# Two network blocks with attention, Fourier and convolution mixers plus feed-forwards

A Trainium2 kernel in Tile, and a series of changes to it. Each change is traced through the code, then its result is given.

Activations stay in SBUF with features on the 128 partitions: `h` is `[P, KT, L2]`, eight feature tiles by 272 positions, and the six parts mixer_ab, mlp, mixer_c, mlp, block2_mix and block2_ffn run in turn. Weights arrive through nc.sync in `raw` tiles with three slots; ScalarE rounds each into an F32R high part and VectorE takes the low remainder, and TensorE multiplies from both. Products collect in PSUM, in four rotating `mm` banks and four `aux_` banks, and are evacuated by post generators whose yields interleave the work of several steps. Each part opens its own tile pool and closes it when its last post is traced. The framework records reads and writes per tile and inserts the semaphores that order engines and DMAs; a slot passes on only after every accessor of its earlier tile.

## The inputs

The reference program's inputs, by name, type and shape:

~~~text
x: float32 [1, 256, 1024]
g_mix: float32 [2, 1024]
g_ffn: float32 [2, 1024]
w_in_ab: float32 [1, 1024, 3672]
gq_a: float32 [1, 128]
gk_a: float32 [1, 128]
w_gate_up: float32 [1, 16, 256]
b_gate: float32 [1, 256]
g_gla: float32 [1, 128]
w_out_ab: float32 [1, 1024, 1024]
w_in_c: float32 [1, 1024, 3072]
gq_c: float32 [1, 128]
gk_c: float32 [1, 128]
w_out_c: float32 [1, 1024, 1024]
w_up: float32 [2, 1024, 4096]
w_down: float32 [2, 4096, 1024]
meta_tokens_2: float32 [16, 1024]
g_mix_pre_2: float32 [1, 1024]
w_in_2: float32 [1, 1024, 4096]
b_gates_2: float32 [1, 2048]
w_fourier_2: float32 [1, 512, 1024]
conv_w_mix_2: float32 [1, 3, 512]
conv_b_mix_2: float32 [1, 512]
w_conv_out_2: float32 [1, 512, 1024]
w_out_2: float32 [1, 1024, 1024]
g_mix_post_2: float32 [1, 1024]
g_ffn_pre_2: float32 [1, 1024]
w_up_2: float32 [1, 1024, 5632]
conv_w_ffn_2: float32 [1, 3, 5632]
conv_b_ffn_2: float32 [1, 5632]
w_down_2: float32 [1, 2816, 1024]
g_ffn_post_2: float32 [1, 1024]
~~~

## The kernel

This version passes the check below. Parts that the changes do not touch are left out, as marked.

~~~python
import math
from contextlib import ExitStack
import numpy as np
import concourse.bass as bass
import concourse.tile as tile
from concourse import mybir
from concourse._compat import with_exitstack
F32 = mybir.dt.float32
F32R = mybir.dt.float32r
I32 = mybir.dt.int32
AF = mybir.ActivationFunctionType
ALU = mybir.AluOpType
PSUM = bass.MemoryType.PSUM
P = 128
D = 1024
T = 256
KT = D // P
META = 16
L2 = META + T
T0 = META - 2
NF = L2 // 2 + 1
NU = L2 - T0
FF1 = 4096
FF2 = 2816
NF2 = FF2 // P
EPS = 1e-6
NEG = -3.0e38
RATE_AB = 3.5
ORDER = ('qa', 'ka', 'og', 'qk', 'va', 'vb')
BIG = 1.0e30
C_SM, C_IQ, C_QB, C_KB, C_VB, C_QA, C_KA, C_VA, C_OG, C_END = (
    0, 128, 640, 896, 1152, 1664, 2176, 2688, 3200, 3712)
_PAR = {}
# ... lines 34 to 44 left out
N_PAR = _layout_par()
_CST = {}
GLA_LEVELS = (1, 2, 4, 8, 16, 32, 64)
def _constants():
    cols = []
    def put(name, a):
        _CST[name] = (sum(c.shape[1] for c in cols), a.shape[1])
        cols.append(np.ascontiguousarray(a, dtype=np.float32))
    i = np.arange(P)
    s, t = i[:, None], i[None, :]
    pos = np.arange(T, dtype=np.float32)
    def rope(rot, period):
        half = rot // 2
        inv = np.power(np.float32(500000.0), -np.arange(half, dtype=np.float32) * np.float32(2.0) / np.float32(rot)).astype(np.float32)
        ang = (pos[:, None] * inv[None, :]).astype(np.float32).astype(np.float64)
        c, sn = np.ones((P, T)), np.zeros((P, T))
        for p in range(P):
            r = p % period
            if r < half:
                c[p], sn[p] = np.cos(ang[:, r]), -np.sin(ang[:, r])
            elif r < rot:
                c[p], sn[p] = np.cos(ang[:, r - half]), np.sin(ang[:, r - half])
        return c, sn
    c, sn = rope(16, 32)
    put("cosI", c)
    put("sinI", sn)
    put("dup", (s == (t % 64)).astype(np.float32))
    sel = np.zeros((P, 8))
    for j in range(8):
        sel[64 + j, j] = 1.0
    put("sel", sel)
    c, sn = rope(32, 32)
    put("cosA", c)
    put("sinA", sn)
    put("ident", (s == t).astype(np.float32))
    for lv in GLA_LEVELS:
        m = (s // (2 * lv) == t // (2 * lv)) & (s % (2 * lv) < lv) & (t % (2 * lv) >= lv)
        m = m.reshape(P, P // (2 * lv), 2, lv)[:, :, 1, :].reshape(P, 64)
        put(f"g{lv}", np.concatenate([m, m], axis=1).astype(np.float32))
    put("ntri", -(s >= t).astype(np.float32))
    put("strict", (s < t).astype(np.float32))
    n = np.arange(P, dtype=np.int64)
    ang = 2.0 * np.pi * ((n[:, None] * n[None, :]) % P) / P
    nrm = 1.0 / np.sqrt(float(P) * L2)
    put("ccsc", np.concatenate([np.cos(ang) * nrm, np.sin(ang) * nrm], axis=1))
    n = np.arange(L2, dtype=np.int64)
    ang = 2.0 * np.pi * ((n[:NF, None] * n[None, T0:]) % L2) / L2
    for name, full in (("cl", np.cos(ang)), ("sl", -np.sin(ang))):
        full = full.astype(np.float32)
        high = ((full.view(np.uint32) + np.uint32(1 << 11)) & np.uint32(0xFFFFF000)).view(np.float32)
        pad = np.zeros((2, 2, P, NU), np.float32)
        for part, a in enumerate((high, full - high)):
            pad[part, 0], pad[part, 1, :NF - P] = a[:P], a[P:]
        put(name, pad.transpose(2, 0, 1, 3).reshape(P, 4 * NU))
    return np.ascontiguousarray(np.concatenate(cols, axis=1))
CST = _constants()
N_CST0 = _CST["cosA"][0]
N_CST1 = _CST["ntri"][0]
O_CST2 = _CST["ccsc"][0]
N_CST2 = CST.shape[1] - O_CST2
class Step:
    def __init__(self, chunk, sel, mm, post=None, flush=False, need=(), gens=(), before=None, after=None, tiles=0,
                 soon=False):
        self.chunk, self.sel, self.mm, self.post = chunk, sel, mm, post
        self.flush, self.need, self.gens, self.before = flush, need, gens, before
        self.after, self.tiles, self.soon, self.w = after, tiles, soon, None
@with_exitstack
def tile_two_blocks(ctx, tc, A, out, upto=None):
    nc = tc.nc
    ctx.enter_context(tc.manual_schedule())
    V, S, PE, G = nc.vector, nc.scalar, nc.tensor, nc.gpsimd
    base = ctx.enter_context(tc.tile_pool(name="base", bufs=1))
    rawp = ctx.enter_context(tc.tile_pool(name="raw", bufs=3))
    splp = ctx.enter_context(tc.tile_pool(name="spl", bufs=1))
    psum = ctx.enter_context(tc.tile_pool(name="psum", bufs=1, space=PSUM))
    turns = {"ax": 0, "bx": 0}
    def bank(tag):
        if tag in turns:
            turns[tag] ^= 1
            tag = ("ba" if tag == "ax" else "dc")[turns[tag]]
        return psum.tile([P, 512], F32, name="aux_" + tag, tag="aux_" + tag, bufs=1)
    def mmbank():
        return psum.tile([P, 512], F32, name="mm", tag="mm", bufs=4)
# ... lines 128 to 141 left out
    def drain(names):
        for n in names:
            while n not in done:
                q = next(q for q in queues if any(x[0] == n for x in queues[q]))
                advance(q)
    chunks = []
    class Chunk:
        def __init__(self, parts):
            self.parts, self.t = parts, None
            self.index = len(chunks)
            chunks.append(self)
        def load(self):
            if self.t is None:
                self.t = rawp.tile([P, 4096], F32, name="raw")
                for view, src in self.parts:
                    nc.sync.dma_start(view(self.t), src)
    def wchunk(w, k0, kt, c0, n, split=1):
        def part(j):
            a, b = j * kt // split, (j + 1) * kt // split
            src = w[(k0 + a) * P:(k0 + b) * P, c0:c0 + n].rearrange("(k p) n -> p k n", p=P)
            return (lambda t: t[:, a * n:b * n].rearrange("p (k n) -> p k n", n=n), src)
        return Chunk([part(j) for j in range(split)])
    def load_ahead(st):
        i = st.chunk.index
        for c in chunks[i:i + 3]:
            c.load()
    def alloc(st):
# ... lines 169 to 171 left out
        hi = splp.tile([P, 1024], F32R, name="whi", bufs=4)
        lo = splp.tile([P, 1024], F32R, name="wlo", bufs=3)
        wh = hi[:, :a * b].rearrange("p (a b) -> p a b", b=b)
        wl = lo[:, :a * b].rearrange("p (a b) -> p a b", b=b)
        st.w = (wh, wl, src)
    def pre_hi(st, part=slice(None)):
        if st.w is None:
            alloc(st)
        wh, wl, src = st.w
        S.activation(wh[:, part], src[:, part], AF.Copy)
    def pre_lo(st, part=slice(None)):
        wh, wl, src = st.w
        V.tensor_tensor(wl[:, part], src[:, part], wh[:, part].bitcast(F32), op=ALU.subtract)
# ... lines 185 to 188 left out
        def start(st):
            for q, name, g in st.gens:
                queues[q].append((name, g()))
# ... lines 192 to 250 left out
    par = base.tile([P, N_PAR], F32, name="par")
    def pcol(name, j=0):
        c = _PAR[name] + j
        return par[:, c:c + 1]
    h = base.tile([P, KT, L2], F32, name="h")
    hx = h[:, :, META:]
    xh = base.tile([P, KT, L2], F32R, name="xh")
    xl = base.tile([P, KT, L2], F32R, name="xl")
    ones = base.tile([P, P], F32, name="ones")
    epsc = base.tile([P, 1], F32, name="epsc")
    onec = base.tile([P, 1], F32, name="onec")
    sqacc = base.tile([P, L2], F32, name="sqacc")
# ... lines 263 to 267 left out
    def load_x(j):
        nc.sync.dma_start(hx[:, 2 * j:2 * j + 2, :], A["xT"][:, 2 * j:2 * j + 2, :])
    def split_x(dst_h, dst_l, src):
        V.tensor_copy(dst_h, src)
        V.tensor_tensor(dst_l, src, dst_h.bitcast(F32), op=ALU.subtract)
    work = ctx.enter_context(tc.tile_pool(name="work", bufs=1))
    def square(j, src, n):
# ... lines 275 to 277 left out
        sq = work.tile([P, L2], F32, name="sq", tag="sq", bufs=2)
        S.activation(sq[:, :n], src, AF.Square)
        return sq
    def add_square(sq, n):
        if sq is not None:
            G.tensor_tensor(sqacc[:, :n], sqacc[:, :n], sq[:, :n], op=ALU.add)
# ... lines 284 to 309 left out
    def rstd_after(n, natural=False, place=None):
        def after():
            box["r"] = stats(n, natural, place=place)
        return after
    def stats(n, natural=False, last=None, place=None):
        w = n + 2 if natural else n
        ps = place() if place else mmbank()
        PE.matmul(ps[:, :n], ones, sqacc[:, :n], start=True, stop=last is None)
        if last is not None:
            PE.matmul(ps[:, :n], ones, last[:, :n], start=False, stop=True)
        if natural:
            for tt in range(2):
                PE.matmul(ps[:, n + tt:n + tt + 1], sqacc[:, tt * P:(tt + 1) * P], ones[:, 0:1],
                          start=False, stop=True, skip_group_check=True)
        v = work.tile([P, L2], F32, name="st_v", tag="st_v")
        y = work.tile([P, L2], F32, name="st_y", tag="st_y")
        r = work.tile([P, L2], F32, name="rstd", tag="rstd", bufs=2)
        v, y, r = v[:, :w], y[:, :w], r[:, :w]
        S.activation(y, ps[:, :w], AF.Ln, scale=1.0 / D, bias=epsc)
        S.activation(y, y, AF.Exp, scale=-0.5)
        V.tensor_scalar(v, ps[:, :w], -0.5 / D, -0.5 * EPS, op0=ALU.mult, op1=ALU.add)
        V.tensor_tensor(v, v, y, op=ALU.mult)
        V.tensor_tensor(v, v, y, op=ALU.mult)
        V.scalar_tensor_tensor(r, v, 1.5, y, op0=ALU.add, op1=ALU.mult)
        return r
    def head_rstd(ps, w, width, tag, bufs=1):
        r = width.tile([P, 512], F32, name=tag, tag=tag, bufs=bufs)
        S.activation(r[:, :w], ps[:, :w], AF.Ln, scale=1.0 / P, bias=epsc)
        S.activation(r[:, :w], r[:, :w], AF.Exp, scale=-0.5)
        return r
# ... lines 340 to 347 left out
    def xmov(n):
        return (lambda k: xh[:, k, :n]), (lambda k: xl[:, k, :n])
# ... lines 350 to 358 left out
    def as_gen(f):
        g = f() if f else None
        if g is not None:
            yield from g
    def begin(f=None):
        def before():
            box["tiles"] = 0
            if f:
                f()
        return before
    def first_steps(ch, place, mov, post, before, after, soon=False):
        for q in range(4):
# ... lines 371 to 376 left out
            steps.append(Step(ch, lambda t, q=q: t.rearrange("p (k n) -> p k n", n=512)[:, 2 * q:2 * q + 2, :], mm,
                              **(dict(post=post, flush=True, before=begin(before), after=after) if q == 3
                                 else dict(tiles=2 * q + 2, soon=soon and q == 0))))
    def two(t):
        return t.rearrange("p (m n) -> p m n", m=2)
    def bc(a, m):
        return a[:, None, :].to_broadcast([P, m, a.shape[1]])
    def mstep(ch, col, place, kcnt, mov, **kw):
        def sel(t):
            return t[:, :kcnt[0] * kcnt[1]].rearrange("p (k n) -> p k n", n=kcnt[1])[:, :, col:col + P]
        def mm(wh, wl):
            mmT(place(), wh, wl, mov[0], mov[1], True, True, skip=True)
        steps.append(Step(ch, sel, mm, **kw))
    def mixer_ab():
        w = A["w_ab"]
        es = ExitStack()
        pool = es.enter_context(tc.tile_pool(name="ab", bufs=1))
        cst = pool.tile([P, N_CST1], F32, name="cst")
        def const(name, lo=0, n=None):
            o, wd = _CST[name]
            return cst[:, o + lo:o + lo + (n or wd - lo)]
        wgu = pool.tile([P, 256], F32, name="wgu")
        def tl(name, shape, dt=F32, bufs=1):
            return pool.tile(shape, dt, name=name, tag=name, bufs=bufs)
        sm = tl("sm", [P, T])
        ikt = tl("ikt", [P, T])
        iqa = pool.tile([P, 4, T], F32, name="iqt", tag="iqpt")
# ... lines 404 to 420 left out
        def tmp(name, bufs):
            return pool.tile([P, 512], F32, name=name, tag=name, bufs=bufs)
        def late_loads():
            chunks[1].load()
            nc.sync.dma_start(cst[:, :N_CST0], A["cst"][:, :N_CST0])
            nc.sync.dma_start(wgu, A["wgu"])
        def later_loads():
            nc.sync.dma_start(cst[:, N_CST0:], A["cst"][:, N_CST0:N_CST1])
            nc.sync.dma_start(h[:, :, 0:META], A["metaT"])
# ... lines 430 to 432 left out
        def rope(x, sh, mask, name):
            p, m = x.shape[0], x.shape[1]
            def table(nm):
                return const(nm + name)[:p, None, :].to_broadcast([p, m, T])
            V.stream_shuffle(sh, x, mask)
# ... lines 438 to 445 left out
            def place():
                if j == 0:
                    b[key] = mmbank()
                return b[key][:, j * T:(j + 1) * T]
            return place
        def ev(dst, key, m=2):
            V.tensor_tensor(dst, two(b[key])[:, :m, :], bc(box["r"][:, :T], m), op=ALU.mult)
        def first_mm(wh, wl):
            mmT(half("sm", 0)(), wh, wl, X256[0], X256[1], True, True, skip=True)
        def second():
            box["r"] = stats(T, natural=True)
            box["rate"] = RATE_AB
        def sm_post():
            yield
            ev(sm[:, None, :], "sm", 1)
# ... lines 461 to 463 left out
        for j in range(4):
            kw = {}
            if j % 2:
                def post(j=j):
                    ev(iqt[j // 2], f"iq{j // 2}")
# ... lines 469 to 473 left out
            mstep(c_iq[j // 2], (j % 2) * P, half(f"iq{j // 2}", j % 2), (8, 256), X256, **kw)
        def heads(nm, ch, dsts, gn):
            for j in range(4):
                kw = {}
                if j % 2:
                    def post(j=j):
                        ev(dsts[j // 2], f"{nm}{j // 2}")
# ... lines 481 to 511 left out
                def post():
                    for tt in range(2):
                        S.activation(dst[:, tt, :], b[key][tt], AF.Copy, scale=box["r"][:, T + tt:T + tt + 1])
                    done.add("ev_" + key)
# ... lines 516 to 521 left out
                    def post(j=j):
                        ev(og[j // 2], f"og{j // 2}")
# ... lines 524 to 564 left out
        def g_idx():
            def logits(rnd):
# ... lines 567 to 573 left out
                return bk
            def relu(bk):
                rl = []
                for e in range(2):
# ... lines 578 to 580 left out
                return rl
            def gather(rnd, rl):
                n, x = (T, 1) if rnd < 2 else (P, 0)
                for c in range(512 // n):
# ... lines 585 to 611 left out
        def g_topk():
            V.memset(score[1][0:64, 192:256], NEG)
            V.memset(score[0][0:64, 64:128], NEG)
            for r in range(8):
                src = score if r == 0 else pen
                m8 = [pool.tile([P, 8], F32, name="m8", tag="m8", bufs=4) for _ in range(2)]
# ... lines 618 to 651 left out
        def g_dsa():
            while "topk" not in done:
                yield
            pt = pool.tile([P, 4, 3, P], F32, name="pt", tag="iqpt")
            sc = P ** -0.5
            def chain(rnd):
# ... lines 658 to 670 left out
                mx = pool.tile([P, 16], F32, name="mx", tag="mx", bufs=3)
# ... lines 672 to 704 left out
            for pr in range(2):
                ps = bank("ax")
                for j in range(2):
# ... lines 708 to 710 left out
                    PE.matmul(ps[:, j * T + P:(j + 1) * T], va[:, 1, hd * P:(hd + 1) * P], pt[:, hd, 2, :],
                              start=False, stop=True, skip_group_check=True)
                pss.append(ps)
            yield
            for pr in range(2):
                S.activation(oh[:, 2 * pr:2 * pr + 2, :], two(pss[pr]), AF.Copy)
            yield
            for pr in range(2):
                V.tensor_tensor(ol[:, 2 * pr:2 * pr + 2, :], two(pss[pr]), oh[:, 2 * pr:2 * pr + 2, :].bitcast(F32),
                                op=ALU.subtract)
            yield 1.3
        def g_gate():
            yield
            ps = bank("bx")
            for j in range(2):
                PE.matmul(ps[:, j * T:(j + 1) * T], wgu[:, j * P:(j + 1) * P], sm, start=j == 0, stop=True,
                          skip_group_check=True)
            yield
            ab, mn = tmp("gd", 3), tmp("gx", 1)
            for j in range(2):
                S.activation(ab[:, j * T:(j + 1) * T], ps[:, j * T:(j + 1) * T], AF.Abs, bias=pcol("b_gate", j))
                V.tensor_scalar(mn[:, j * T:(j + 1) * T], ps[:, j * T:(j + 1) * T], pcol("b_gate", j), 0.0,
                                op0=ALU.add, op1=ALU.min)
            S.activation(ab, ab, AF.Exp, scale=-1.0)
            S.activation(ab, ab, AF.Ln, bias=onec)
            yield 0.7
            V.tensor_tensor(mn, mn, ab, op=ALU.subtract)
            for j in range(2):
                V.tensor_tensor_scan(bcum[:, j, :], onec.to_broadcast([P, T]), mn[:, j * T:(j + 1) * T], 0.0,
                                     op0=ALU.mult, op1=ALU.add)
            yield 1.3
        def g_gla():
            av = attd.rearrange("p (a e) t -> p e a t", e=2)
            def diagonal():
                bk = [bank("bx"), bank("bx")]
                for a in range(2):
                    for blk in range(2):
                        for e in range(2):
                            r = slice(64 * e, 64 * e + 64)
                            PE.matmul(bk[e][:, (2 * a + blk) * P:(2 * a + blk + 1) * P], kb[r, a, blk * P:(blk + 1) * P],
                                      qb[r, a, blk * P:(blk + 1) * P], start=(a == 0 and blk == 0), stop=True,
                                      skip_group_check=True)
                yield
                for e in range(2):
                    V.tensor_tensor(av[:, e].rearrange("p a (k t) -> p a k t", t=P),
                                    bk[e].rearrange("p (a k t) -> p a k t", a=2, k=2),
                                    const("ident")[:, None, None, :].to_broadcast([P, 2, 2, P]), op=ALU.mult)
            def level(i, lv):
                def v(x):
                    return x.rearrange("p h (n w l) -> p (h n) w l", w=2, l=lv)
                d = two(tmp("gd", 3))
                n = T // (2 * lv)
                xq = xqs[i % 2]
                ref = v(bcum)[:, :, 0, lv - 1:lv].to_broadcast([P, 2 * n, lv])
                V.tensor_tensor(v(d)[:, :, 0, :], ref, v(bcum)[:, :, 0, :], op=ALU.subtract)
                V.tensor_tensor(v(d)[:, :, 1, :], v(bcum)[:, :, 1, :], ref, op=ALU.subtract)
                S.activation(d, d, AF.Exp, scale=1.0 / 16.0)
                yield
                V.tensor_tensor(v(d)[:, :, 0, :], v(d)[:, :, 0, :], v(kb)[:, :, 0, :], op=ALU.mult)
                if lv == 128:
                    V.tensor_tensor(v(d)[:, :, 1, :], v(d)[:, :, 1, :], v(qb)[:, :, 1, :], op=ALU.mult)
                else:
                    for e in range(2):
                        r = slice(64 * e, 64 * e + 64)
                        V.tensor_tensor(xq[r, :, :, e, :].rearrange("p a b (n l) -> p (a b) n l", l=lv),
                                        v(d)[r].rearrange("p (c n) w l -> p c n w l", c=4)[:, :, :, 1, :],
                                        v(qb)[r].rearrange("p (c n) w l -> p c n w l", c=4)[:, :, :, 1, :], op=ALU.mult)
                yield
                if lv == 128:
                    bk = [bank("bx"), bank("bx")]
                    for a in range(2):
                        for e in range(2):
                            r = slice(64 * e, 64 * e + 64)
                            PE.matmul(bk[e][:, a * P:(a + 1) * P], d[r, a, 0:P], d[r, a, P:2 * P], start=a == 0, stop=True,
                                      skip_group_check=True)
                    yield
                    ao = atto.rearrange("p (a e) t -> p e a t", e=2)
                    for e in range(2):
                        S.activation(ao[:, e], bk[e][:, :2 * P].rearrange("p (a t) -> p a t", a=2), AF.Copy)
                else:
                    bk = bank("bx")
                    o = bk.rearrange("p (e c t) -> p e c t", e=2, c=4)
                    for a in range(2):
                        for blk in range(2):
                            c = 2 * a + blk
                            PE.matmul(o[:, :, c, :], d[:, a, blk * P:(blk + 1) * P], xq[:, a, blk], start=c == 0, stop=True,
                                      skip_group_check=True)
                    yield
                    mk = const(f"g{lv}").bitcast(I32).rearrange("p (n l) -> p n l", l=lv)[:, None].to_broadcast([P, 2, n, lv])
                    for e in range(2):
                        dst = av[:, e].rearrange("p a (n w l) -> p a n w l", w=2, l=lv)[:, :, :, 1, :]
                        V.copy_predicated(dst, mk, bk[:, e * T:(e + 1) * T].rearrange("p (a n l) -> p a n l", a=2, l=lv))
# ... lines 803 to 823 left out
        def g_glao():
            while not {"ev_vb", "rope"} <= done:
                yield
            pss, sqs, obs, rs = [], [], [], []
            for pr in range(2):
                ps = bank("bx")
                for j in range(2):
                    hd = 2 * pr + j
                    o = ps[:, j * T:(j + 1) * T]
                    PE.matmul(o[:, :P], vb[:, 0, hd * P:(hd + 1) * P], attd[:, hd, 0:P], start=j == 0, stop=True,
                              skip_group_check=True)
                    PE.matmul(o[:, P:], vb[:, 0, hd * P:(hd + 1) * P], atto[:, hd, :], start=False, stop=False,
                              skip_group_check=True)
                    PE.matmul(o[:, P:], vb[:, 1, hd * P:(hd + 1) * P], attd[:, hd, P:], start=False, stop=True,
                              skip_group_check=True)
                pss.append(ps)
            yield
            for pr in range(2):
                sq = tmp(("gx", "ropes")[pr], 1)
                S.activation(sq, pss[pr], AF.Square)
                sqs.append(sq)
            yield
            while not {"silu0", "silu1"} <= done:
                yield
            for pr in range(2):
                ob = tmp("gd", 3)
                V.scalar_tensor_tensor(two(ob), two(pss[pr]), pcol("g_gla"), og[pr], op0=ALU.mult, op1=ALU.mult)
                obs.append(ob)
            for pr in range(2):
                ps = bank("bx")
                PE.matmul(ps, ones, sqs[pr], start=True, stop=True)
                rs.append(head_rstd(ps, 512, pool, ("qb_t", "qc_t")[pr]))
            yield 1.3
            for pr in range(2):
                V.tensor_tensor(obs[pr], obs[pr], rs[pr], op=ALU.mult)
                S.activation(oh[:, 4 + 2 * pr:6 + 2 * pr, :], two(obs[pr]), AF.Copy)
            yield 1.3
            for pr in range(2):
                dst = slice(4 + 2 * pr, 6 + 2 * pr)
                V.tensor_tensor(ol[:, dst, :], two(obs[pr]), oh[:, dst, :].bitcast(F32), op=ALU.subtract)
            box["rate"] = 99.0
        out_proj(A["w_out_ab"], (lambda k: oh[:, k, :]), (lambda k: ol[:, k, :]), "g_ffn0",
                 (["dsa"], ["glao"], ()), es)
    def out_proj(w, bh, bl, gname, need, es):
        banks = []
        ch = wchunk(w, 0, 4, 0, 1024)
        for mp in range(4):
            def mm(wh, wl, mp=mp):
                banks.append(mmbank())
                for j in range(2):
                    mmT(banks[mp][:, j * T:(j + 1) * T], wh[:, :, j * P:(j + 1) * P], wl[:, :, j * P:(j + 1) * P],
                        bh, bl, j == 0, False, skip=True)
# ... lines 876 to 878 left out
        for kp in range(2):
            for half in range(2):
                def mm(wh, wl, kp=kp, half=half):
                    for j in range(4):
                        o = banks[2 * half + j // 2][:, (j % 2) * T:(j % 2 + 1) * T]
                        mmT(o, wh[:, :, j * P:(j + 1) * P], wl[:, :, j * P:(j + 1) * P], lambda k: bh(4 + 2 * kp + k),
                            lambda k: bl(4 + 2 * kp + k), False, kp == 1, skip=True)
                def post(half=half):
                    def one(mp):
                        hp = hx[:, 2 * mp:2 * mp + 2, :]
                        V.tensor_tensor(hp, hp, two(banks[mp]), op=ALU.add)
                        yield
                        yield from prep(2 * mp, gname)
# ... lines 892 to 905 left out
    def mlp(layer, gname, lo, n):
        wu, wd = A["w_up"][layer], A["w_down"][layer]
        st = {}
        def start():
            st["es"] = ExitStack()
            pool = st["es"].enter_context(tc.tile_pool(name=f"mlp{layer}", bufs=1))
            st["hh"] = pool.tile([P, 32, T], F32R, name="hh")
            st["hl"] = pool.tile([P, 32, T], F32R, name="hl")
            st["pool"] = pool
        b = {}
        def place(m, new):
            if new and m % 2 == 0:
                b[m // 2] = mmbank()
            return b[m // 2][:, (m % 2) * T:(m % 2 + 1) * T], m % 2 == 0
        early = []
        for m in range(32):
            if m % 4 == 0:
                ch = wchunk(wu, 0, 8, m * P, 512)
            def mm(wh, wl, m=m):
                if m % 2 == 0:
                    b[m // 2] = mmbank()
                mmT(b[m // 2][:, (m % 2) * T:(m % 2 + 1) * T], wh, wl, X256[0], X256[1], True, True, skip=True)
            def post(m=m):
                u = st["pool"].tile([P, 512], F32, name="u", tag="u", bufs=2)
                V.scalar_tensor_tensor(two(u), two(b[m // 2]), 0.0, bc(box["r"][:, :T], 2), op0=ALU.max, op1=ALU.mult)
                q = st["pool"].tile([P, 512], F32, name="q", tag="q", bufs=2)
# ... lines 932 to 949 left out
                    def region(mq, j):
                        return ((mq, j // 2), j % 2) if mq == 0 else ((mq, j), 0)
# ... lines 952 to 968 left out
    def mixer_c():
        w = A["w_in_c"]
        st = {}
        def start():
            es = st["es"] = ExitStack()
            pool = st["pool"] = es.enter_context(tc.tile_pool(name="mc", bufs=1))
            for nm in ("v0", "v1"):
                st[nm] = pool.tile([P, 2, 512], F32, name=nm)
            st["oh"] = pool.tile([P, 8, T], F32R, name="c_oh")
            st["ol"] = pool.tile([P, 8, T], F32R, name="c_ol")
            st["ntri"] = pool.tile([P, P], F32, name="ntri")
            st["strict"] = pool.tile([P, P], F32, name="strict")
# ... lines 981 to 983 left out
            st["ncon"] = pool.tile([P, P], F32, name="ncon")
            V.memset(st["ncon"], -1.0)
            for nm, src in (("onesr", ones), ("ntrir", st["ntri"])):
                st[nm] = pool.tile([P, P], F32R, name=nm)
                S.activation(st[nm], src, AF.Copy)
            st["outside"] = pool.tile([P, P], F32, name="outside")
            V.tensor_scalar(st["outside"], st["strict"], 1.0, BIG, op0=ALU.subtract, op1=ALU.mult)
            st["gq"] = pool.tile([P, 1], F32, name="gqs")
            V.tensor_scalar(st["gq"], pcol("gq_c"), P ** -0.5, None, op0=ALU.mult)
        b = {}
        def tmp(name, bufs=2):
            return st["pool"].tile([P, 512], F32, name=name, tag=name, bufs=bufs)
        def tmpr(name):
            return st["pool"].tile([P, 512], F32R, name=name, tag=name, bufs=2)
# ... lines 998 to 1063 left out
                def post(half=half):
                    for tt in range(2):
                        S.activation(st[f"v{half}"][:, tt, :], b["v", half][tt], AF.Copy,
                                     scale=box["r"][:, T + tt:T + tt + 1])
                    st["v", half] = True
# ... lines 1069 to 1072 left out
        def qk_steps(half):
            for hp in range(2):
                c0 = (4 * half + 2 * hp) * P
                def part(i, c0=c0):
                    src = w[:, 1024 * i + c0:1024 * i + c0 + T].rearrange("(k p) n -> p k n", p=P)
                    return (lambda t: t.rearrange("p (i k n) -> p i k n", i=2, n=T)[:, i], src)
# ... lines 1079 to 1082 left out
                        def mm(wh, wl, hd=hd, i=i):
                            if i == 0:
                                b["ps", hd] = mmbank()
                            mmT(b["ps", hd][:, i * T:(i + 1) * T], wh, wl, X256[0], X256[1], True, True, skip=True)
                        def post(hd=hd):
                            b["qk", hd] = tmp("qk", 5)
                            V.tensor_tensor(two(b["qk", hd]), two(b["ps", hd]), bc(box["r"][:, :T], 2), op=ALU.mult)
# ... lines 1090 to 1099 left out
            def close(self):
                st["es"].close()
        out_proj(A["w_out_c"], (lambda k: st["oh"][:, k, :]), (lambda k: st["ol"][:, k, :]), "g_ffn1",
                 ([f"head{i}" for i in range(4)], ["head4", "head5"], ["head6", "head7"]), Es())
    def block2_mix():
# ... lines 1105 to 1107 left out
        def start():
            es = st["es"] = ExitStack()
            pool = st["pool"] = es.enter_context(tc.tile_pool(name="b2", bufs=1))
            st["u"] = pool.tile([P, 4, L2], F32, name="u2")
            st["cc"] = pool.tile([P, N_CST2], F32, name="cst2")
            nc.scalar.dma_start(st["cc"], A["cst"][:, O_CST2:])
            st["uo"] = pool.tile([P, NF], F32, name="uo")
            V.memset(st["uo"], 0.0)
            st["cr"] = pool.tile([P, 8, NU], F32R, name="cr")
            st["ci"] = pool.tile([P, 4, NU + 2], F32, name="ci")
            V.memset(st["ci"][:, :, 0:1], 0.0)
            V.memset(st["ci"][:, :, NU + 1:NU + 2], 0.0)
            st["gt"] = pool.tile([P, 16, NU], F32, name="gt")
            for nm in ("yh", "yl"):
                st[nm] = pool.tile([P, 8, NU], F32R, name=nm)
            st["mh"], st["ml"] = xh[:, :, :NU], xl[:, :, :NU]
        def cc(name, lo=0, n=None):
            o, wd = _CST[name]
            return st["cc"][:, o - O_CST2 + lo:o - O_CST2 + lo + (n or wd)]
        def tmp(name, bufs=2):
            return st["pool"].tile([P, 512], F32, name=name, tag=name, bufs=bufs)
        def rr():
            return box["r"][:, T0:L2]
        mov = (lambda k: xh[:, k, T0:L2]), (lambda k: xl[:, k, T0:L2])
        movf = (lambda k: xh[:, k, :]), (lambda k: xl[:, k, :])
        def g_tables():
            cr = st["cc"][:, 2 * P:].rearrange("p (m n) -> p m n", n=NU)
            for i in range(4):
                yield
                S.activation(st["cr"][:, 2 * i:2 * i + 2], cr[:, 2 * i:2 * i + 2], AF.Copy)
        def g_fourier(g):
            yield
            u, uo = st["u"][:, g, :], st["uo"]
            mirror = u[:, L2 - 1:NF - 1:-1]
            V.tensor_tensor(uo[:, 1:NF - 1], u[:, 1:NF - 1], mirror, op=ALU.subtract)
            V.tensor_tensor(u[:, 1:NF - 1], u[:, 1:NF - 1], mirror, op=ALU.add)
            yield
            ps = bank("ax")
            for i, x in enumerate((u, uo)):
                for j in range(2):
                    n = P if j == 0 else NF - P
                    PE.matmul(ps[:n, (2 * j + i) * P:(2 * j + i + 1) * P], x[:, j * P:j * P + n], cc("ccsc", i * P, P),
                              start=i == 0 and j == 0, stop=True, skip_group_check=True)
            zh, zl = (st["pool"].tile([P, 512], F32R, name=nm, tag=nm, bufs=2) for nm in ("zh", "zl"))
            yield
            for a in (ps[:, 0:2 * P], zh[:, 0:2 * P], zl[:, 0:2 * P]), (ps[:NF - P, 2 * P:], zh[:NF - P, 2 * P:], zl[:NF - P, 2 * P:]):
                S.activation(a[1], a[0], AF.Copy)
                V.tensor_tensor(a[2], a[0], a[1].bitcast(F32), op=ALU.subtract)
            yield
            while "tables" not in done:
                yield
            ps = bank("ax")
            for j in range(2):
                n = P if j == 0 else NF - P
                for i, nm in enumerate(("cl", "sl")):
                    c = slice((2 * j + i) * P, (2 * j + i + 1) * P)
                    ch, cl = (st["cr"][:n, (2 * i + part) * 2 + j, :] for part in range(2))
                    PE.matmul(ps[:, :NU], zh[:n, c], ch, start=i == 0 and j == 0, stop=False)
                    PE.matmul(ps[:, :NU], zh[:n, c], cl, start=False, stop=False)
                    PE.matmul(ps[:, :NU], zl[:n, c], ch, start=False, stop=i == 1 and j == 1)
            yield
            S.activation(st["yh"][:, g, :], ps[:, :NU], AF.Copy)
            V.tensor_tensor(st["yl"][:, g, :], ps[:, :NU], st["yh"][:, g, :].bitcast(F32), op=ALU.subtract)
        def col_steps(ch, n_cols, m, mv, n, post, **kw):
            def mm(wh, wl):
                b["cur", m] = mmbank()
                mmT(b["cur", m][:, :n], wh, wl, mv[0], mv[1], True, True)
            steps.append(Step(ch, lambda t: t.rearrange("p (k n) -> p k n", n=512)[:, :, (m % 4) * P:(m % 4 + 1) * P], mm,
                              lambda: post(m, b["cur", m]), **kw))
        def u_post(m, ps):
            V.tensor_tensor(st["u"][:, m, :], ps[:, :L2], box["r"][:, :L2], op=ALU.mult)
        def cg_post(m, ps):
            V.tensor_tensor(st["ci"][:, m - 4, 1:NU + 1], ps[:, :NU], rr(), op=ALU.mult)
        def vb_post(m, ps):
# ... lines 1182 to 1187 left out
            cv = st["cv", j] = st["pool"].tile([P, NU], F32, name=f"cv{j}")
# ... lines 1189 to 1212 left out
                def place(m, new):
                    if new:
                        b["cur", m] = mmbank() if m == 0 else bank("ax") if m < 3 else bank("c")
                    return b["cur", m][:, :L2], True
# ... lines 1217 to 1222 left out
        for mq in range(2):
            def part(i, mq=mq):
                src = A["w_fourier_2" if i == 0 else "w_conv_out_2"][:, mq * 512:(mq + 1) * 512].rearrange("(k p) n -> p k n", p=P)
                return (lambda t: t.rearrange("p (i k n) -> p i k n", i=2, n=512)[:, i], src)
# ... lines 1227 to 1229 left out
                def mm(wh, wl, m=m):
                    b["m", m] = [mmbank(), mmbank()]
                    for i in range(2):
                        mmT(b["m", m][i][:, :NU], wh[:, 4 * i:4 * i + 4, :], wl[:, 4 * i:4 * i + 4, :],
                            lambda k: st["yh"][:, 4 * i + k, :], lambda k: st["yl"][:, 4 * i + k, :], True, True)
# ... lines 1235 to 1246 left out
        for mq in range(2):
            ch = wchunk(A["w_out_2"], 0, 8, mq * 512, 512)
            for j in range(4):
                m = 4 * mq + j
                def mm(wh, wl, m=m):
                    b["o", m] = mmbank()
                    mmT(b["o", m][:, :NU], wh, wl, lambda k: st["mh"][:, k, :], lambda k: st["ml"][:, k, :], True, True)
                def post(m=m):
                    ps = b["o", m][:, :NU]
                    if m == 0:
                        st["mg"] = st["pool"].tile([P, 8, NU], F32, name="mg")
# ... lines 1258 to 1263 left out
                    else:
                        r = stats(NU, last=sq)
                        for mp in range(4):
                            t, hp = st["mg"][:, 2 * mp:2 * mp + 2, :], h[:, 2 * mp:2 * mp + 2, T0:]
                            V.tensor_tensor(t, t, bc(r[:, :NU], 2), op=ALU.mult)
                            V.tensor_tensor(hp, hp, t, op=ALU.add)
                            yield from prep(2 * mp, "g_ffn_pre", T0, NU, 2)
                        st["es"].close()
                steps.append(Step(ch, lambda t, j=j: t.rearrange("p (k n) -> p k n", n=512)[:, :, j * P:(j + 1) * P], mm, post,
                                  flush=m == 0))
    def block2_ffn():
# ... lines 1275 to 1277 left out
        def start():
            es = st["es"] = ExitStack()
            pool = st["pool"] = es.enter_context(tc.tile_pool(name="f2", bufs=1))
            st["hh"] = pool.tile([P, NF2, T], F32R, name="f_hh")
            st["hl"] = pool.tile([P, NF2, T], F32R, name="f_hl")
            st["up"] = [pool.tile([P, NU + 1], F32, name=f"up{i}") for i in range(6)]
            for t in st["up"]:
                V.memset(t[:, NU:NU + 1], 0.0)
        mov = xmov(NU)
        cnt = [0]
        for jp in range(NF2 // 2):
            def part(i, jp=jp):
                c = i * FF2 + jp * T
                src = wu[:, c:c + T].rearrange("(k p) n -> p k n", p=P)
                if jp == 0:
                    return (lambda t: t.rearrange("p (k i n) -> p k i n", i=2, n=T)[:, :, i], src)
                return (lambda t: t.rearrange("p (i k n) -> p i k n", i=2, n=T)[:, i], src)
            ch = Chunk([part(0), part(1)])
            early = []
            for jj in range(2):
                j = 2 * jp + jj
                for i in range(2):
                    def mm(wh, wl, j=j, i=i):
                        b[j, i] = mmbank()
                        mmT(b[j, i][:, :NU], wh, wl, mov[0], mov[1], True, True)
                    def post(j=j, i=i):
                        u = st["up"][cnt[0] % 6]
                        cnt[0] += 1
                        c = i * NF2 + j
                        V.tensor_tensor(u[:, :NU], b[j, i][:, :NU], box["r"][:, :NU], op=ALU.mult)
                        yield
                        o = st["pool"].tile([P, T], F32, name="cvo", tag="cvo", bufs=8)
                        S.activation(o, u[:, 2:T + 2], AF.Identity, scale=pcol("cw_ffn", 44 + c), bias=pcol("cb_ffn", c))
                        yield
                        V.scalar_tensor_tensor(o, u[:, 1:T + 1], pcol("cw_ffn", c), o, op0=ALU.mult, op1=ALU.add)
                        V.scalar_tensor_tensor(o, u[:, 3:T + 3], pcol("cw_ffn", 88 + c), o, op0=ALU.mult, op1=ALU.add)
                        yield
                        if i == 0:
                            S.activation(o, o, AF.Gelu_apprx_tanh)
                            st["a", j] = o
                        else:
                            V.tensor_tensor(o, o, st["a", j], op=ALU.mult)
                            yield
                            S.activation(st["hh"][:, j, :], o, AF.Copy)
                            yield
                            V.tensor_tensor(st["hl"][:, j, :], o, st["hh"][:, j, :].bitcast(F32), op=ALU.subtract)
                    if jp == 0:
                        early.append(post)
                    else:
                        steps.append(Step(ch, lambda t, i=i, jj=jj: t.rearrange("p (i k n) -> p i k n", i=2, n=T)[:, i, :, jj * P:(jj + 1) * P],
                                          mm, post))
            if jp == 0:
                def place(m, new):
                    if new:
                        b[m % 2, m // 2] = mmbank() if m == 0 else bank("abc"[m - 1])
                    return b[m % 2, m // 2][:, :NU], True
                first_steps(ch, place, mov, lambda early=early: together([g() for g in early]), before=start,
                            after=rstd_after(NU, place=lambda: bank("d")), soon=True)
        kcs = [(0, 8), (8, 8), (16, 6)]
        for mq in range(2):
            for ki, (k0, kn) in enumerate(kcs):
                ch = wchunk(wd, k0, kn, mq * 512, 512)
                for j in range(4):
                    def region(mq, j):
                        return ((mq, j // 2), j % 2) if mq == 0 else ((mq, j), 0)
                    def mm(wh, wl, mq=mq, ki=ki, k0=k0, j=j):
                        key, half = region(mq, j)
                        if ki == 0 and half == 0:
# ... lines 1346 to 1348 left out
                    def post(mq=mq, j=j):
# ... lines 1350 to 1352 left out
                        if m0 == 0:
                            st["fg"] = st["pool"].tile([P, 8, T], F32, name="fg")
                            S.preload_act_table_set("natural_log_exp_and_others")
                        sqs = [square(m0 + i, ps[:, i * T:(i + 1) * T], T) for i in range(n)]
                        for i in range(n):
                            S.activation(st["fg"][:, m0 + i, :], ps[:, i * T:(i + 1) * T], AF.Copy, scale=pcol("g_ffn_post", m0 + i))
                        if m0 < 7:
                            yield
                            for sq in sqs:
                                add_square(sq, T)
                        else:
                            r = stats(T, last=sqs[0])
                            for mp in range(4):
                                t = st["fg"][:, 2 * mp:2 * mp + 2, :]
                                V.tensor_tensor(t, t, bc(r[:, :T], 2), op=ALU.mult)
                                V.tensor_tensor(t, t, hx[:, 2 * mp:2 * mp + 2, :], op=ALU.add)
                                nc.sync.dma_start(out[:, 2 * mp:2 * mp + 2, :], t)
                            st["es"].close()
                    steps.append(Step(ch, lambda t, kn=kn, j=j: t[:, :kn * 512].rearrange("p (k n) -> p k n", n=512)[:, :, j * P:(j + 1) * P],
                                      mm, post if ki == 2 and (mq or j % 2) else None))
    parts = [("ab", mixer_ab), ("mlp0", lambda: mlp(0, "g_mix1", META, T)), ("c", mixer_c),
             ("mlp1", lambda: mlp(1, "g_mix_pre", 0, L2)), ("mix2", block2_mix), ("ffn2", block2_ffn)]
    for name, f in parts:
        f()
        if name == upto:
            break
    run()
    if upto and upto != "ffn2":
        nc.sync.dma_start(out, hx)
_ARRAYS = ("xT", "metaT", "par", "cst", "wgu", "w_ab", "w_out_ab", "w_in_c", "w_out_c", "w_up", "w_down", "w_in_2",
           "w_fourier_2", "w_conv_out_2", "w_out_2", "w_up_2", "w_down_2")
def _pack(inputs):
    f = {k: np.asarray(v) for k, v in inputs.items()}
    def cols(a):
        return np.asarray(a).reshape(-1, P).T
# ... lines 1388 to 1412 left out
def _build(arrays, upto=None):
# ... lines 1414 to 1416 left out
    aps = {k: nc.dram_tensor(f"in_{k}_dram", v.shape, mybir.dt.from_np(v.dtype), kind="ExternalInput").ap()
           for k, v in arrays.items()}
    out = nc.dram_tensor("out_0_dram", (P, KT, T), F32, kind="ExternalOutput").ap()
# ... lines 1420 to 1430 left out
~~~

## The check

Each version is built for the chip and then run in the instruction-level simulator with its race detector on. The run must end, and the outputs must be finite and agree with the reference within bounds. A version can fail by a data race (a PSUM bank conflict among them), a semaphore race, a deadlock, NaN or inf, wrong values, a read of memory that it has not written, or a refusal by the build. The simulator fills memory that was never written with NaN and refuses most reads of bytes that still belong to an earlier tile. Tile gives a tile its slot at its first write; tiles of one tag take their slots in the order in which the code first writes them, while other ready work may be reordered; a deadlock over slots is found when the kernel is built.

## Change 1, to the kernel above

~~~diff
--- before.py
+++ after.py
@@ -1280,6 +1280,9 @@
             pool = st["pool"] = es.enter_context(tc.tile_pool(name="f2", bufs=1))
             st["hh"] = pool.tile([P, NF2, T], F32R, name="f_hh")
             st["hl"] = pool.tile([P, NF2, T], F32R, name="f_hl")
+            st["ident"] = pool.tile([P, P], F32, name="ident")
+            o = _CST["ident"][0]
+            nc.scalar.dma_start(st["ident"], A["cst"][:, o:o + P])
             st["up"] = [pool.tile([P, NU + 1], F32, name=f"up{i}") for i in range(6)]
             for t in st["up"]:
                 V.memset(t[:, NU:NU + 1], 0.0)
@@ -1306,21 +1309,26 @@
                         c = i * NF2 + j
                         V.tensor_tensor(u[:, :NU], b[j, i][:, :NU], box["r"][:, :NU], op=ALU.mult)
                         yield
-                        o = st["pool"].tile([P, T], F32, name="cvo", tag="cvo", bufs=8)
-                        S.activation(o, u[:, 2:T + 2], AF.Identity, scale=pcol("cw_ffn", 44 + c), bias=pcol("cb_ffn", c))
+                        if i == 0:
+                            st["taps", j] = [st["pool"].tile([P, 2, T], F32, name=f"tap{x}", tag=f"tap{x}", bufs=4) for x in range(2)]
+                        o, *p = st["taps", j]
+                        S.activation(o[:, i], u[:, 2:T + 2], AF.Identity, scale=pcol("cw_ffn", 44 + c), bias=pcol("cb_ffn", c))
+                        for x, t in enumerate(p):
+                            S.activation(t[:, i], u[:, 1 + 2 * x:T + 1 + 2 * x], AF.Copy, scale=pcol("cw_ffn", 88 * x + c))
                         yield
-                        V.scalar_tensor_tensor(o, u[:, 1:T + 1], pcol("cw_ffn", c), o, op0=ALU.mult, op1=ALU.add)
-                        V.scalar_tensor_tensor(o, u[:, 3:T + 3], pcol("cw_ffn", 88 + c), o, op0=ALU.mult, op1=ALU.add)
+                        V.scalar_tensor_tensor(o[:, i], u[:, 3:T + 3], pcol("cw_ffn", 88 + c), o[:, i], op0=ALU.mult, op1=ALU.add)
+                        if i == 0:
+                            return
+                        for t in p:
+                            V.tensor_tensor(o, o, t, op=ALU.add)
                         yield
-                        if i == 0:
-                            S.activation(o, o, AF.Gelu_apprx_tanh)
-                            st["a", j] = o
-                        else:
-                            V.tensor_tensor(o, o, st["a", j], op=ALU.mult)
-                            yield
-                            S.activation(st["hh"][:, j, :], o, AF.Copy)
-                            yield
-                            V.tensor_tensor(st["hl"][:, j, :], o, st["hh"][:, j, :].bitcast(F32), op=ALU.subtract)
+                        S.activation(o[:, 0], o[:, 0], AF.Gelu_apprx_tanh)
+                        yield
+                        V.tensor_tensor(o[:, 1], o[:, 1], o[:, 0], op=ALU.mult)
+                        yield
+                        S.activation(st["hh"][:, j, :], o[:, 1], AF.Copy)
+                        yield
+                        V.tensor_tensor(st["hl"][:, j, :], o[:, 1], st["hh"][:, j, :].bitcast(F32), op=ALU.subtract)
                     if jp == 0:
                         early.append(post)
                     else:
@@ -1362,11 +1370,18 @@
                                 add_square(sq, T)
                         else:
                             r = stats(T, last=sqs[0])
-                            for mp in range(4):
-                                t = st["fg"][:, 2 * mp:2 * mp + 2, :]
-                                V.tensor_tensor(t, t, bc(r[:, :T], 2), op=ALU.mult)
-                                V.tensor_tensor(t, t, hx[:, 2 * mp:2 * mp + 2, :], op=ALU.add)
-                                nc.sync.dma_start(out[:, 2 * mp:2 * mp + 2, :], t)
+                            ps = bank("a")
+                            PE.matmul(ps, st["ident"], hx[:, 0:2, :], start=True, stop=False)
+                            for k0, kn in ((0, 2), (2, 2), (4, 2), (6, 1), (7, 1)):
+                                t, sl, queue = st["fg"][:, k0:k0 + kn, :], slice(k0, k0 + kn), nc.sync
+                                V.tensor_tensor(t, t, bc(r[:, :T], kn), op=ALU.mult)
+                                if k0:
+                                    V.tensor_tensor(t, t, hx[:, sl, :], op=ALU.add)
+                                else:
+                                    PE.matmul(ps, st["ident"], t, start=False, stop=True)
+                                    t, queue = st["pool"].tile([P, 2, T], F32, name="out0"), nc.scalar
+                                    S.activation(t, two(ps), AF.Copy)
+                                queue.dma_start(out[:, sl, :], t)
                             st["es"].close()
                     steps.append(Step(ch, lambda t, kn=kn, j=j: t[:, :kn * 512].rearrange("p (k n) -> p k n", n=512)[:, :, j * P:(j + 1) * P],
                                       mm, post if ki == 2 and (mq or j % 2) else None))
~~~

The change loads an identity tile, builds the FFN's convolution taps in paired tap0/tap1 tiles so that one post finishes both halves, and forms the first output pair in PSUM. Two things are to be checked: whether both halves of tap0 and tap1 are written before the i == 1 post adds them, and whether bank("a") is free and accumulates both ident matmuls before its copy to out0.

The i == 0 post makes one tap0 and one tap1, each `[P, 2, T]`; `o, *p` names tap0 as o and puts tap1 in p. Each post writes plane i of both by activation, then adds the third tap into `o[:, i]`. Both posts yield twice before that, and i == 0 stands first in `early` and in `steps`. The kernel already needs this lead: `st["a", j] = o` and its read both follow the third yield. So plane 0 is traced before `V.tensor_tensor(o, o, t, op=ALU.add)`, which waits for every overlapping write.

In the first steps aux_a serves `b[1, 0]`, read by the multiply into u. The last post's own accumulator is read by `square` and the `fg` copies, both above `bank("a")`. The new tile is one 2 KiB bank. Its first matmul has start=True and lays down hx; the second, over the same 512 columns, has start=False. The Trainium skill's page on PSUM says such a matmul adds where the bit is set. The copy to out0 depends on both and takes hx + t.

Verdict: it passes the check.

Result: the version passed the check.

## Change 2, on top of change 1

~~~diff
--- before.py
+++ after.py
@@ -18,7 +18,7 @@
 META = 16
 L2 = META + T
 T0 = META - 2
-NF = L2 // 2 + 1
+NR = L2 // 2 + 1 - P
 NU = L2 - T0
 FF1 = 4096
 FF2 = 2816
@@ -87,15 +87,15 @@
     ang = 2.0 * np.pi * ((n[:, None] * n[None, :]) % P) / P
     nrm = 1.0 / np.sqrt(float(P) * L2)
     put("ccsc", np.concatenate([np.cos(ang) * nrm, np.sin(ang) * nrm], axis=1))
-    n = np.arange(L2, dtype=np.int64)
-    ang = 2.0 * np.pi * ((n[:NF, None] * n[None, T0:]) % L2) / L2
-    for name, full in (("cl", np.cos(ang)), ("sl", -np.sin(ang))):
+    n = np.arange(P + NR, dtype=np.int64)
+    ang = 2.0 * np.pi * ((n[:, None] * np.arange(T0, L2)) % L2) / L2
+    c, sn = np.cos(ang), -np.sin(ang)
+    rest = np.zeros((P, NU))
+    rest[:NR], rest[NR:2 * NR] = c[P:], sn[P:]
+    for name, full in (("cl", c[:P]), ("sl", sn[:P]), ("rl", rest)):
         full = full.astype(np.float32)
         high = ((full.view(np.uint32) + np.uint32(1 << 11)) & np.uint32(0xFFFFF000)).view(np.float32)
-        pad = np.zeros((2, 2, P, NU), np.float32)
-        for part, a in enumerate((high, full - high)):
-            pad[part, 0], pad[part, 1, :NF - P] = a[:P], a[P:]
-        put(name, pad.transpose(2, 0, 1, 3).reshape(P, 4 * NU))
+        put(name, np.concatenate([high, full - high], axis=1))
     return np.ascontiguousarray(np.concatenate(cols, axis=1))
 CST = _constants()
 N_CST0 = _CST["cosA"][0]
@@ -1111,9 +1111,11 @@
             st["u"] = pool.tile([P, 4, L2], F32, name="u2")
             st["cc"] = pool.tile([P, N_CST2], F32, name="cst2")
             nc.scalar.dma_start(st["cc"], A["cst"][:, O_CST2:])
-            st["uo"] = pool.tile([P, NF], F32, name="uo")
-            V.memset(st["uo"], 0.0)
-            st["cr"] = pool.tile([P, 8, NU], F32R, name="cr")
+            st["uo"] = pool.tile([P, P], F32, name="uo")
+            V.memset(st["uo"][:, 0:1], 0.0)
+            st["rest"] = pool.tile([P, 4, NR], F32, name="rest")
+            V.memset(st["rest"], 0.0)
+            st["cr"] = pool.tile([P, 6, NU], F32R, name="cr")
             st["ci"] = pool.tile([P, 4, NU + 2], F32, name="ci")
             V.memset(st["ci"][:, :, 0:1], 0.0)
             V.memset(st["ci"][:, :, NU + 1:NU + 2], 0.0)
@@ -1132,39 +1134,42 @@
         movf = (lambda k: xh[:, k, :]), (lambda k: xl[:, k, :])
         def g_tables():
             cr = st["cc"][:, 2 * P:].rearrange("p (m n) -> p m n", n=NU)
-            for i in range(4):
+            for i in range(3):
                 yield
                 S.activation(st["cr"][:, 2 * i:2 * i + 2], cr[:, 2 * i:2 * i + 2], AF.Copy)
         def g_fourier(g):
             yield
-            u, uo = st["u"][:, g, :], st["uo"]
-            mirror = u[:, L2 - 1:NF - 1:-1]
-            V.tensor_tensor(uo[:, 1:NF - 1], u[:, 1:NF - 1], mirror, op=ALU.subtract)
-            V.tensor_tensor(u[:, 1:NF - 1], u[:, 1:NF - 1], mirror, op=ALU.add)
+            u, uo, rest = st["u"][:, g, :], st["uo"], st["rest"]
+            m = P + NR - 1
+            first, mirror = u[:, 1:P], u[:, L2 - 1:L2 - P:-1]
+            V.tensor_tensor(uo[:, 1:], first, mirror, op=ALU.subtract)
+            V.tensor_tensor(first, first, mirror, op=ALU.add)
+            for i, op in ((0, ALU.add), (3, ALU.subtract)):
+                V.tensor_tensor(rest[:, i, :NR - 1], u[:, P:m], u[:, L2 - P:m:-1], op=op)
+            V.tensor_copy(rest[:, 0, NR - 1:], u[:, m:m + 1])
             yield
             ps = bank("ax")
-            for i, x in enumerate((u, uo)):
-                for j in range(2):
-                    n = P if j == 0 else NF - P
-                    PE.matmul(ps[:n, (2 * j + i) * P:(2 * j + i + 1) * P], x[:, j * P:j * P + n], cc("ccsc", i * P, P),
-                              start=i == 0 and j == 0, stop=True, skip_group_check=True)
-            zh, zl = (st["pool"].tile([P, 512], F32R, name=nm, tag=nm, bufs=2) for nm in ("zh", "zl"))
-            yield
-            for a in (ps[:, 0:2 * P], zh[:, 0:2 * P], zl[:, 0:2 * P]), (ps[:NF - P, 2 * P:], zh[:NF - P, 2 * P:], zl[:NF - P, 2 * P:]):
-                S.activation(a[1], a[0], AF.Copy)
-                V.tensor_tensor(a[2], a[0], a[1].bitcast(F32), op=ALU.subtract)
+            for i, x in enumerate((u[:, :P], uo)):
+                PE.matmul(ps[:, i * P:(i + 1) * P], x, cc("ccsc", i * P, P), start=i == 0, stop=True, skip_group_check=True)
+            for i in range(2):
+                PE.matmul(ps[:2 * NR, 2 * P:3 * P], rest[:, 2 * i:2 * i + 2, :], cc("ccsc", i * P, P), start=False, stop=i == 1,
+                          skip_group_check=True)
+            zh, zl = (st["pool"].tile([P, 3 * P], F32R, name=nm, tag=nm, bufs=2) for nm in ("zh", "zl"))
+            yield
+            for n, c in ((P, slice(0, 2 * P)), (2 * NR, slice(2 * P, 3 * P))):
+                S.activation(zh[:n, c], ps[:n, c], AF.Copy)
+                V.tensor_tensor(zl[:n, c], ps[:n, c], zh[:n, c].bitcast(F32), op=ALU.subtract)
             yield
             while "tables" not in done:
                 yield
             ps = bank("ax")
-            for j in range(2):
-                n = P if j == 0 else NF - P
-                for i, nm in enumerate(("cl", "sl")):
-                    c = slice((2 * j + i) * P, (2 * j + i + 1) * P)
-                    ch, cl = (st["cr"][:n, (2 * i + part) * 2 + j, :] for part in range(2))
-                    PE.matmul(ps[:, :NU], zh[:n, c], ch, start=i == 0 and j == 0, stop=False)
-                    PE.matmul(ps[:, :NU], zh[:n, c], cl, start=False, stop=False)
-                    PE.matmul(ps[:, :NU], zl[:n, c], ch, start=False, stop=i == 1 and j == 1)
+            for i in range(3):
+                n = P if i < 2 else 2 * NR
+                c = slice(i * P, (i + 1) * P)
+                ch, cl = st["cr"][:n, 2 * i, :], st["cr"][:n, 2 * i + 1, :]
+                PE.matmul(ps[:, :NU], zh[:n, c], ch, start=i == 0, stop=False)
+                PE.matmul(ps[:, :NU], zh[:n, c], cl, start=False, stop=False)
+                PE.matmul(ps[:, :NU], zl[:n, c], ch, start=False, stop=i == 2)
             yield
             S.activation(st["yh"][:, g, :], ps[:, :NU], AF.Copy)
             V.tensor_tensor(st["yl"][:, g, :], ps[:, :NU], st["yh"][:, g, :].bitcast(F32), op=ALU.subtract)
~~~

The change folds the cosine and sine rows past the first 128 positions into one block of 2 * NR rows, with a new rl table and a rest tile. Two things are to be checked: whether the two matmuls into ps[:2 * NR, 2 * P:3 * P] sum correctly with rest's zero planes intact, and whether the mirror slices and table rows pair each column with its own row.

NR is 9. The matmul on `u[:, :P]` has start=True and covers 128 partitions, so it clears the bits of the whole bank in all four quadrants, as the Trainium skill's PSUM page states. Into columns 256:384 of 18 partitions the first matmul brings planes 0 and 1, the second planes 2 and 3, both with start=False. The first finds clear bits and overwrites; the second adds. Planes 1 and 2 are zeroed once, and g_fourier writes only planes 0 and 3, so rows 0 to 8 are the cosine part and rows 9 to 17 the sine part.

`mirror` runs from 271 down to 145 against 1 to 127, and `u[:, L2 - P:m:-1]` from 144 down to 137 against 128 to 135: each pair sums to 272. Position 136 is copied alone, and its sine entry stays zero. `rest[:NR]` holds `c[P:]` and `rest[NR:2 * NR]` holds `sn[P:]`, the same row order. The three tables give six planes, read as 2 * i and 2 * i + 1.

Verdict: it passes the check.

Result: the version passed the check.

## Change 3, to the kernel above

~~~diff
--- before.py
+++ after.py
@@ -726,7 +726,7 @@
                 PE.matmul(ps[:, j * T:(j + 1) * T], wgu[:, j * P:(j + 1) * P], sm, start=j == 0, stop=True,
                           skip_group_check=True)
             yield
-            ab, mn = tmp("gd", 3), tmp("gx", 1)
+            ab, mn = tmp("gd", 2), tmp("gx", 2)
             for j in range(2):
                 S.activation(ab[:, j * T:(j + 1) * T], ps[:, j * T:(j + 1) * T], AF.Abs, bias=pcol("b_gate", j))
                 V.tensor_scalar(mn[:, j * T:(j + 1) * T], ps[:, j * T:(j + 1) * T], pcol("b_gate", j), 0.0,
@@ -758,7 +758,7 @@
             def level(i, lv):
                 def v(x):
                     return x.rearrange("p h (n w l) -> p (h n) w l", w=2, l=lv)
-                d = two(tmp("gd", 3))
+                d, x = two(tmp("gd", 2)), two(tmp("gx", 2))
                 n = T // (2 * lv)
                 xq = xqs[i % 2]
                 ref = v(bcum)[:, :, 0, lv - 1:lv].to_broadcast([P, 2 * n, lv])
@@ -766,9 +766,9 @@
                 V.tensor_tensor(v(d)[:, :, 1, :], v(bcum)[:, :, 1, :], ref, op=ALU.subtract)
                 S.activation(d, d, AF.Exp, scale=1.0 / 16.0)
                 yield
-                V.tensor_tensor(v(d)[:, :, 0, :], v(d)[:, :, 0, :], v(kb)[:, :, 0, :], op=ALU.mult)
+                V.tensor_tensor(v(x)[:, :, 0, :], v(d)[:, :, 0, :], v(kb)[:, :, 0, :], op=ALU.mult)
                 if lv == 128:
-                    V.tensor_tensor(v(d)[:, :, 1, :], v(d)[:, :, 1, :], v(qb)[:, :, 1, :], op=ALU.mult)
+                    V.tensor_tensor(v(x)[:, :, 1, :], v(d)[:, :, 1, :], v(qb)[:, :, 1, :], op=ALU.mult)
                 else:
                     for e in range(2):
                         r = slice(64 * e, 64 * e + 64)
@@ -781,7 +781,7 @@
                     for a in range(2):
                         for e in range(2):
                             r = slice(64 * e, 64 * e + 64)
-                            PE.matmul(bk[e][:, a * P:(a + 1) * P], d[r, a, 0:P], d[r, a, P:2 * P], start=a == 0, stop=True,
+                            PE.matmul(bk[e][:, a * P:(a + 1) * P], x[r, a, 0:P], x[r, a, P:2 * P], start=a == 0, stop=True,
                                       skip_group_check=True)
                     yield
                     ao = atto.rearrange("p (a e) t -> p e a t", e=2)
@@ -839,14 +839,14 @@
                 pss.append(ps)
             yield
             for pr in range(2):
-                sq = tmp(("gx", "ropes")[pr], 1)
+                sq = tmp("gx", 2)
                 S.activation(sq, pss[pr], AF.Square)
                 sqs.append(sq)
             yield
             while not {"silu0", "silu1"} <= done:
                 yield
             for pr in range(2):
-                ob = tmp("gd", 3)
+                ob = tmp("gd", 2)
                 V.scalar_tensor_tensor(two(ob), two(pss[pr]), pcol("g_gla"), og[pr], op0=ALU.mult, op1=ALU.mult)
                 obs.append(ob)
             for pr in range(2):
~~~

The change gives gd and gx two slots each, has level write its kb product to a separate gx tile, and puts both g_glao squares in gx. Two things are to be checked: whether two slots per tag cover all gd and gx tiles alive at once, and whether each matmul in level, at every lv, reads the tile that holds the kb product.

Every printed request for gd now says 2, and every one for gx says 2. g_gate takes one of each, and `level` takes one of each. g_glao holds two gx squares until their `ones` matmuls and two gd products until the final subtract. No printed generator holds more than two tiles of either tag, and a reused slot waits for its earlier readers, so the slot counts hold as far as the printed lines show.

In `level`, d first receives the exponentials in both halves. The kb product now goes to `v(x)[:, :, 0, :]`, leaving the first half of d as the bare exponential. At lv == 128 the matmuls read `x[r, a, 0:P]` and `x[r, a, P:2 * P]`, both written. At every smaller lv the matmul is still `PE.matmul(o[:, :, c, :], d[:, a, blk * P:(blk + 1) * P], xq[:, a, blk]`, and no printed line reads x there.

The mask `g{lv}` keeps rows with `s % (2 * lv) < lv`, exactly the half of d that lacks kb. `V.copy_predicated` stores those scores in attd, which g_glao multiplies by vb. All seven levels of GLA_LEVELS thus contribute finite scores without their keys, and the output is wrong.

Verdict: it gives wrong values.

Result: the version gave wrong values.

~~~text
output 0 (1, 256, 1024): relative error 1.376e+00 (under 2e-2 is asked for); farthest at (0, 118, 245): 89.009521484375 for -106.37932586669922
~~~
